# A change to a kernel

A Trainium2 kernel in raw Bass. Each change is traced through the code before it is run; then its result is given, and at the end why.

## The inputs

From the reference program:

~~~python
D_MODEL = 1024
BATCH = 1
SEQ = 256
DEPTH = 2
N_BRANCH = 4
MIX_W = D_MODEL // N_BRANCH
HEAD_DIM = 64
CONV_A_K = 31
NA_HEADS = MIX_W // HEAD_DIM
NA_ROWS = 8
NA_COLS = 16
GRID_W = 64
DIL_HEADS = MIX_W // HEAD_DIM
DIL_PAIRS = ((128, 1), (512, 4), (2048, 16))
SWA_Q_HEADS = MIX_W // HEAD_DIM
SWA_KV_HEADS = SWA_Q_HEADS // 2
SWA_WINDOW = 128
Q_BLOCK = 128
ROPE_THETA = 500000.0
ROPE_DIMS = HEAD_DIM // 4
D_FF = 2816
FFN_CONV_K = 3
EPS = 1e-6
NEG_INF = -1e30
IN_SIZES = (
    N_BRANCH * D_MODEL,
    2 * MIX_W,
    3 * NA_HEADS * HEAD_DIM,
    3 * DIL_HEADS * HEAD_DIM,
    SWA_Q_HEADS * HEAD_DIM,
    2 * SWA_KV_HEADS * HEAD_DIM,
)
N_IN = sum(IN_SIZES)
IN_SPLITS = [int(s) for s in np.cumsum(IN_SIZES)[:-1]]
CTX_LEN = 256
N_MOD = 9
D_MIX = 1024
F_GROUPS = 4
F_GROUP_DIM = 64
F_W = F_GROUPS * F_GROUP_DIM
CONV_HEADS = 4
CONV_HEAD_DIM = 64
CONV_W = CONV_HEADS * CONV_HEAD_DIM
CONV_K = 3
MLA_HEADS = 8
QK_NOPE = 64
QK_ROPE = 32
V_DIM = 64
OFF_F = 0
def setup_inputs(seed=0):
    out = dict(first_inputs(seed))
    for name, value in second_inputs(seed + 1).items():
        if name != "x":
            out[name + "_2"] = value
    return out
def setup_inputs(seed=0):
    import zlib
    import numpy as np
    out = dict(_drawn_inputs(seed))
    spreads = {}
    factors = {'g_mix': 3.826,
     'gate_b': 8.0,
     'a_conv_b': 5.487,
     'a_ln_g': 4.441,
     'a_ln_b': 8.0,
     'na_qn': 8.0,
     'na_kn': 8.0,
     'na_rpb': 3.624,
     'dil_qn': 8.0,
     'dil_kn': 8.0,
     'swa_qn': 8.0,
     'swa_kn': 8.0,
     'swa_sink': 8.0,
     'g_ffn': 2.687,
     'ffn_conv_b': 5.36,
     'ctx_2': 5.291,
     'ffn1_norm_2': 8.0,
     'mix_norm_2': 7.998,
     'q_norm_2': 64.0,
     'w_uq_2': 2.941,
     'kv_norm_2': 64.0,
     'ffn2_norm_2': 64.0,
     'final_norm_2': 8.162}
    for name, (base, spread) in spreads.items():
        noise = np.random.default_rng([zlib.crc32(name.encode()), seed]).standard_normal(out[name].shape)
        drawn = base * np.exp(spread * noise) if base else spread * noise
        out[name] = __import__('jax').numpy.asarray(drawn.astype(out[name].dtype))
    for name, factor in factors.items():
        out[name] = (out[name] * factor).astype(out[name].dtype)
    return out
~~~

## The kernel

This version passes the check below. Parts that the changes do not touch are left out, as marked.

~~~python
from contextlib import ExitStack
import numpy as np
import concourse.bass as bass
from concourse import mybir
ALU = mybir.AluOpType
ACT = mybir.ActivationFunctionType
F32 = mybir.dt.float32
F32R = mybir.dt.float32r
AX_X = mybir.AxisListType.X
P = 128
DEPTH = 2
D = 1024
DC = D // P
SEQ = 256
# ... lines 15 to 23 left out
FC = FF // P
# ... lines 25 to 38 left out
TAPS = (3, 3, 1, 0, 3, 0, 0, 0)
# ... lines 40 to 42 left out
RAW = 4
NEG = -1e30
LAG = {512: 3, 256: 6}
MLA_SCALE = float(NOPE + ROPE) ** -0.5
def table_arrays():
# ... lines 48 to 52 left out
    inv = np.float32(500000.0) ** (-np.arange(0, 16, 2, dtype=np.float32) / np.float32(16))
# ... lines 54 to 73 left out
    inv = (np.float32(1.0) / np.float32(10000.0) ** (np.arange(0, 16, 2, dtype=np.float32) / np.float32(16))).astype(np.float32)
# ... lines 75 to 77 left out
        for half in range(2):
# ... lines 79 to 94 left out
SHARED = ("ident", "ones", "heads")
# ... lines 96 to 106 left out
def plan_stream(A):
# ... lines 108 to 112 left out
    def cols(w, at0, step, width):
# ... lines 114 to 149 left out
        for name, first, width, tiles in (("q01", 1024, 256, 2), ("q2", 1280, 128, 1), ("kv", 1408, 256, 2)):
# ... lines 151 to 168 left out
        p.s0, p.t0 = at_s, t
# ... lines 170 to 182 left out
        p.after = q
# ... lines 184 to 240 left out
def build(nc, A, out, tables, where):
    phases, mod_phases, order = plan_stream(A)
# ... lines 243 to 271 left out
    for r in rows:
        done, n = 0, r.shape[0]
        while done < n:
# ... lines 275 to 278 left out
            else:
                pieces.append((b, p0, take, 0, P, r[done:done + take, :]))
            done += take
        r0 += n
    with ExitStack() as ctx:
        def sem(name):
            return ctx.enter_context(nc.semaphore(name))
        def psum(name, shape):
            return ctx.enter_context(nc.psum_tensor(name, shape, F32))
        def sb_in(scope):
            return lambda name, shape, dt=F32: scope.enter_context(nc.sbuf_tensor(name, shape, dt))
# ... lines 290 to 293 left out
        def lead(behind):
            return [P, (behind - sum(held[1:])) % 512 // 4 or 128]
# ... lines 296 to 299 left out
        sq = sb("sq", [P, 2, 512])
        root = sb("root", [P, 512])
        rstd = sb("rstd", [P, 512])
        few = sb("few", [P, 16])
        inv = sb("inv", [P, 16])
# ... lines 305 to 307 left out
        eps = sb("eps", [P, 1])
# ... lines 309 to 311 left out
        mods = sb("mods", [P, DEPTH, N_MOD * DC, 2])
        mod_gs = sb("mod_gs", [P, DEPTH, 3, DC, 2])
        mod_gates = sb("mod_gates", [P, DEPTH, 3, DC, 2])
        esink = sb("esink", [P, 2, 4])
        sink = sb("sink", [P, DEPTH, 4])
# ... lines 317 to 324 left out
        with ExitStack() as s:
            q = sb_in(s)
            stage = q("stage", [P, 2, D])
            prow = q("prow", [P, row_blocks, P])
        with ExitStack() as s1:
# ... lines 330 to 333 left out
            with ExitStack() as s:
# ... lines 335 to 345 left out
                t1 = q("t1", [P, sum(where[k][1] for k in BLOCK1)])
            with ExitStack() as s:
# ... lines 348 to 354 left out
                cstage = q("cstage", [P, 2, D])
        with ExitStack() as s2:
# ... lines 357 to 360 left out
            h2_lo = q("h2_lo", [P, DC, 512], F32R)
            with ExitStack() as s:
                q = sb_in(s)
                a2_hi = q("a2_hi", [P, FH, 512], F32R)
# ... lines 365 to 370 stand in the diff
                fr = q("fr", [P, 2, 512])
                cb = q("cb", [P, 2, 512])
                u2 = q("u2", [P, 2, 2, SEQ + 2])
                lat = q("lat", [P, 5, 512])
# ... lines 375 to 378 left out
                qrope = q("qrope", [P, 2, 512])
                kn = q("kn", [P, 4, 512])
                v2 = q("v2", [P, 4, 512])
                fab = q("fab", [P, 2, 2, 256])
# ... lines 383 to 389 stand in the diff
        turns = psum("turns", [P, 1024])
        stat = psum("stat", [P, 512])
        op_ = psum("op", [P, 512])
        acc, sp_, (ptp, rotp) = ([b[:, i * 512:(i + 1) * 512] for i in range(2)] for b in (acc2, sp2, turns))
        ident = tab(shared, SHARED, "ident")
        ones = tab(shared, SHARED, "ones")
        heads = tab(shared, SHARED, "heads")
        def pcol(key, c=0):
            a = column[key]
            return par[:, a + c:a + c + 1]
        def pcol_at(key, off, j, i):
            if i is None:
                return pcol(key, off + j)
# ... lines 403 to 408 left out
        s_accfree = sem("s_accfree")
# ... lines 410 to 416 left out
        s_turned = sem("s_turned")
        s_sq = sem("s_sq")
        s_sum = sem("s_sum")
        s_flat = sem("s_flat")
        s_root = sem("s_root")
        s_rstd = sem("s_rstd")
# ... lines 423 to 425 left out
        s_plain = sem("s_plain")
# ... lines 427 to 436 left out
        s_olo = sem("s_olo")
# ... lines 438 to 467 left out
        s_f1e = sem("s_f1e")
        s_f2 = sem("s_f2")
        s_f2hi = sem("s_f2hi")
        s_f2lo = sem("s_f2lo")
# ... lines 472 to 477 stand in the diff
                self.n = {}
            def __call__(self, key, k=0):
                self.n[key] = self.n.get(key, 0) + k
                return self.n[key]
# ... lines 482 to 485 left out
        def norm_x(nseg, gain, hi, lo, bias=None, gain_of=None, split=False):
            def g(c, seg):
                return gain_of(c, seg) if gain_of else pcol(gain, c)
            return dict(chunks=[[(resid(c, s), s * SEQ, SEQ) for s in range(nseg)] for c in range(DC)],
                        width=nseg * SEQ, mat=ones, scale=1.0 / D,
                        jobs=[(resid(c, s), s * SEQ, SEQ, g(c, s), bias(c, s) if bias else None,
# ... lines 492 to 494 left out
        def norm_rows(src, n, width, gain, hi, lo, c0):
            return dict(chunks=[[(src[:, c, 0:width], 0, width)] for c in range(n)],
                        width=width, mat=ones, scale=1.0 / (n * P),
                        jobs=[(src[:, c, 0:width], 0, width, pcol(gain, c), None,
                               hi[:, c0 + c, 0:width], lo[:, c0 + c, 0:width]) for c in range(n)])
# ... lines 500 to 502 left out
        def norm_heads(l, p):
            pair = head_tiles(p)
            w = 256 * (2 if p < 5 else 1)
            return dict(chunks=[[(pair, 0, w)]], width=w, mat=heads, scale=1.0 / DH,
                        jobs=[(pair, 0, w, pcol((qk_gain[p], l)), None, pair, None)])
        def norm_conv(l):
# ... lines 509 to 516 stand in the diff
                for i in range(2):
                    r = [slice(DH * e, DH * e + DH) for e in range(2)]
                    tq, tk = (4 * br + i, 4 * br + 2 + i) if br < 2 else (8 + i, 10)
                    vc = [256 * br + DH * (2 * i + e) if br < 2 else 512 + DH * e for e in range(2)]
                    ch = 2 * (br + 1) + i
                    same = tab(t1, BLOCK1, ("na_bias", "dil_bias", "swa_bias")[br])
                    out_.append(dict(
                        scores=[[(qk[r[e], tq, P * t:P * t + P], qk[r[e], tk, :]) for t in range(2)] for e in range(2)],
                        v=[[v1[:, kt, vc[e]:vc[e] + DH] for kt in range(2)] for e in range(2)],
                        bias=rpb[:, 2 * i:2 * i + 2, :] if br == 0 else
# ... lines 527 to 531 left out
        def pairs_block2(last):
            out_ = []
            def score(h, q0, k0, n):
                r, rr = slice(DH * (h % 2), DH * (h % 2) + DH), slice(ROPE * (h % 4), ROPE * (h % 4) + ROPE)
                return [(qn[r, h // 2, q0:q0 + P], kn[r, h // 2, k0:k0 + n]),
                        (qrope[rr, h // 4, q0:q0 + P], krope[rr, k0:k0 + n])]
            for seg in range(1 if last else 2):
                for i in range(MLA_H // 2):
                    for tiles in (((0,), (1,)) if seg == 0 else ((0, 1),)):
                        q0 = seg * SEQ + P * tiles[0]
                        w = P * len(tiles)
                        out_.append(dict(
# ... lines 544 to 546 left out
                            v=[[v2[:, 2 * seg + kt, VD * (2 * i + e):VD * (2 * i + e) + VD] for kt in range(512 // w)]
                               for e in range(2)],
                            w=w, hi=h2_hi[:, 4 + i, q0:q0 + w], lo=h2_lo[:, 4 + i, q0:q0 + w]))
            return out_
# ... lines 551 to 564 stand in the diff
                          gain_of=lambda c, s: mod_gs[:, l, i, c, s:s + 1], split=l == DEPTH - 1 and i == 1)
        sg_conv = u1[:, :, 0:SEQ]
        def conv_out(k):
            return hf[:, (k - 1) % 2, 0:SEQ]
        def bank_of(ph, j, m, ring=2):
            if ring == 4 and ph.tiles == DC:
                return (acc, sp_)[m // 2 % 2][(ph.t0 + m) % 2]
            return (sp_ if ring == 4 and j % 2 else acc)[(ph.t0 + ph.tiles * j + m) % 2]
        def down_bank(ph, j):
            pairs = (acc, sp_) if ph.name[0] == "1" else (sp_, acc)
# ... lines 575 to 577 left out
        def mod_batches():
            given, free = {}, 0
            for key, us in SITES.items():
                bank = op_ if key[0] == "mid" else stat
                given.update({lu: (bank, e, free) for e, lu in enumerate(us)})
# ... lines 583 to 589 left out
        def _(sp):
            def load(ph, j, g, unit):
                dst = raw[:, g % RAW, 0:ph.el]
                dst = dst.rearrange("p (c n) -> p c n", c=ph.shape[0])
                for where_to, src in ph.parts:
                    sp.dma_start(where_to(dst), src(unit)).then_inc(s_raw[g % RAW], 16)
            def slot_free(g):
# ... lines 597 to 599 left out
                if p.split:
                    sp.wait_ge(s_lo, p.s0 + j + 1)
                else:
                    sp.wait_ge(s_modmm, mod_at(p, j) + 1)
            for ph in phases:
                given = [j for j in range(ph.n) if ph.mods[j]]
                head = min(ph.n, given[-1] + 1 + RAW) if given else 0
                if head == 0 and ph.n > 2 * RAW:
                    for p, j in (order[g - RAW] for g in ph.g[0:RAW]):
                        if not p.split:
                            sp.wait_ge(s_modmm, mod_at(p, j) + 1)
                for j, i in steps(sp, ph.n, head):
                    if i is None:
                        slot_free(ph.g[j])
                        load(ph, j, ph.g[j], j)
                        for l, u in ph.mods[j]:
                            mod = mod_phases[l]
                            slot_free(mod.g[u])
                            load(mod, u, mod.g[u], u)
# ... lines 619 to 627 stand in the diff
            pool.memset(cond[:, :, :], 0.0).then_inc(s_condzero, 1)
            for b, p0, take, c0, c1, src in pieces[1::2]:
                pool.dma_start(prow[p0:p0 + take, b, c0:c1], src).then_inc(s_prow_odd, 16)
            for l in range(DEPTH):
                pool.dma_start(sink[:, l, :], A["swa_sink"][l:l + 1, :].broadcast_to([P, 4])).then_inc(s_sink, 16)
            pool.wait_ge(s_turned, 4 + row_turns)
            a, n = where[BLOCK1[0]][0], t1.shape[1]
            pool.dma_start(t1[:, :], tables[:, a:a + n]).then_inc(s_tab1, 16)
            for l in range(DEPTH):
# ... lines 637 to 642 left out
                for half in range(2):
                    for t in range(2):
                        for h in range(4):
                            r = 2 * t + half
                            off = base.offset + h * RPB_R * RPB_C + (NA_ROWS - 1 - r) * RPB_C + NA_COLS - 1
                            src = bass.AP(tensor=base.tensor, offset=off - (GRID_W - 1), ap=[[1, GRID_W], [RPB_C, 4], [1, GRID_W]])
                            dst = rpb[half * GRID_W:(half + 1) * GRID_W, h, t * 256:(t + 1) * 256]
# ... lines 650 to 666 left out
            pool.wait_ge(s_accfree, by_name[f"1.{DEPTH - 1}.up"].t0)
            pool.dma_start(cstage[:, :, :], A["ctx_2"][0].rearrange("(t p) d -> p t d", p=P)).then_inc(s_cx, 16)
            for l in range(DEPTH):
# ... lines 670 to 675 left out
        def _(pe):
            n = Count()
            def turn(blocks):
                k = n("turn", 1)
                if k > 2:
                    pe.wait_ge(s_turned, k - 2)
                for b, src in enumerate(blocks):
                    r = src.shape[0]
                    ins = pe.transpose((ptp, op_)[k % 2][:, b * P:b * P + r], src, ident[0:r, 0:r])
                ins.then_inc(s_turn, 1)
            def norm(spec):
                if len(spec["chunks"]) == DC:
                    w_ = spec["width"]
                    pe.wait_ge(s_sum, n("sum", DC - 1))
                    if n("norm"):
                        pe.wait_ge(s_flat, n("norm"))
                    if n("mod"):
                        pe.wait_ge(s_modout, n("mod"))
                    pe.matmul(stat[:, 0:w_], spec["mat"], rstd[:, 0:w_], start=True, stop=False)
                    pe.wait_ge(s_sq, n("sq", sum(len(parts) for parts in spec["chunks"])))
                    pe.matmul(stat[:, 0:w_], spec["mat"], sq[:, n("sum") % 2, 0:w_], start=False, stop=True)\
                      .then_inc(s_sum, 1)
                    n("sum", 1)
                    n("norm", 1)
                    return
                for c, parts in enumerate(spec["chunks"]):
                    k = n("sq", len(parts))
                    pe.wait_ge(s_sq, k)
                    if c == 0 and n("norm"):
                        pe.wait_ge(s_flat, n("norm"))
                    if c == 0 and n("mod"):
                        pe.wait_ge(s_modout, n("mod"))
                    pe.matmul(stat[:, 0:spec["width"]], spec["mat"], sq[:, n("sum") % 2, 0:spec["width"]],
                              start=(c == 0), stop=(c == len(spec["chunks"]) - 1)).then_inc(s_sum, 1)
                    n("sum", 1)
                n("norm", 1)
            def unit(name, j, i, hi, lo, width, weights, c0=0, ring=2):
# ... lines 713 to 734 left out
            def first_units(name, hi, lo, width, fresh):
# ... lines 736 to 738 left out
                for step in range(DC + lag):
                    if step < DC:
                        pe.wait_ge(s_hl, n("hl", fresh))
                    for e, k in ((0, step), (1, step - lag)):
# ... lines 743 to 746 left out
                        for m in range(2):
                            bank = bank_of(ph, e, m, 4)[:, 0:width]
                            cols = slice(k * 256 + m * P, k * 256 + m * P + P)
# ... lines 750 to 770 left out
            def values(t, hi, lo, c0, nk, tok, wcols, slot, width):
# ... lines 772 to 774 left out
                cols = slice(tok * P, tok * P + P)
# ... lines 776 to 791 left out
            def head_turn(a):
                b = n("job") + a
                pe.wait_ge(s_prob, b + 1)
                pe.wait_ge(s_pts, b) if b else pe.wait_ge(s_turned, n("turn"))
# ... lines 796 to 800 left out
            def head_weigh(a, job):
                b = n("job") + a
                pe.wait_ge(s_pts, b + 1)
                if b:
                    pe.wait_ge(s_olo, b)
# ... lines 806 to 810 left out
            def flip(l, h):
# ... lines 812 to 817 left out
                pe.matmul(sp_[h % 2][:, :], tab(t1, BLOCK1, "flip"), rpb[:, h, :], start=True, stop=True).then_inc(s_flip, 1)
            def rotate(l, p):
                pe.wait_ge(s_plain, 8 * l + p + 1)
                bank, w = rotp if p == 2 else op_, 512 if p < 5 else 256
                if p == 3:
                    pe.wait_ge(s_turned, n("turn"))
                if p == 4:
                    pe.wait_ge(s_olo, n("job") + 1)
# ... lines 826 to 850 left out
            def pair_weigh(a, job):
                b = n("job") + a
                pe.wait_ge(s_pts, b + 1)
                pe.wait_ge(s_olo, b)
# ... lines 855 to 874 left out
            def gap_mods(name):
                pe.wait_ge(s_flat, n("norm"))
# ... lines 877 to 887 left out
            for l in range(DEPTH):
# ... lines 889 to 921 left out
                for k in range(DC):
                    bank, cols = acc[ph.t0 % 2][:, 0:SEQ], slice(k * 256, k * 256 + P)
# ... lines 924 to 943 left out
                pe.wait_ge(s_flat, n("norm"))
                for lu in SITES["slot", l, 0]:
                    mod_unit(*lu)
                for k in range(1, len(pairs)):
# ... lines 948 to 962 left out
                    if late:
                        pe.wait_ge(s_flat, n("norm"))
# ... lines 965 to 981 left out
                for j in range(BRANCHES):
# ... lines 983 to 985 left out
                    else:
                        pe.wait_ge(s_olo, n("job") - len(pairs) + 2 * br)
# ... lines 988 to 992 left out
                for k in range(DC):
                    pe.wait_ge(s_mixlo, DC * l + k + 1)
                    for m in range(2):
                        cols = slice(k * 256 + m * P, k * 256 + m * P + P)
# ... lines 997 to 1018 left out
            for l in range(DEPTH):
# ... lines 1020 to 1045 left out
                norm(norm_rows(qr, 3, T, ("q_norm_2", l), h2_hi, h2_lo, 4))
                unit(nm + "kr", 0, None, h2_hi, h2_lo, 512, plain(P))
                norm(norm_rows(kvr, 2, 512, ("kv_norm_2", l), h2_hi, h2_lo, 2))
                pe.wait_ge(s_tab2, 16 * (l + 1))
                for seg in range(1 if last else 2):
                    f = n("four")
                    if seg == 0:
                        pe.wait_ge(s_exp, n("job"))
                        pe.wait_ge(s_pts, n("job"))
                        pe.wait_ge(s_turned, n("turn"))
                    for ch in range(2):
                        if f:
                            pe.wait_ge(s_f1e, 2 * f)
                        for nt in range(2):
                            ins = pe.matmul(sp_[ch][:, nt * 256:(nt + 1) * 256],
# ... lines 1061 to 1068 left out
                    for ch in range(2):
                        for nt in range(2):
                            for part, name in enumerate(("dft_c", "dft_s")):
                                ins = pe.matmul(ptp[:, ch * 256:(ch + 1) * 256], fab[:, ch, nt, part * P:(part + 1) * P],
# ... lines 1073 to 1077 left out
                pe.matmul(rotp[:, 0:SEQ], tab(t2, BLOCK2, "rot2"), krope[:, 0:SEQ], start=True, stop=True).then_inc(s_rot, 1)
# ... lines 1079 to 1086 left out
                for m in range(4):
                    t = ph.t0 + m
                    pe.wait_ge(s_accfree, t - 1)
                    for k in range(2):
                        wh, wl = (w[:, s, k * D + m * P:k * D + m * P + P] for w in (whi, wlo))
# ... lines 1092 to 1095 left out
                for tok in range(4):
                    values(ph.t0 + 4 + tok, h2_hi, h2_lo, 2, 2, tok,
                           lambda w, s_, k: w[:, s_, k * D + 512:(k + 1) * D], s, 512)
                pe.wait_ge(s_accfree, by_name[nm + "ukv"].t0)
                pe.wait_ge(s_roped, rope2_done(l, 0))
                for m in range(2):
                    ins = pe.matmul(rotp[:, m * SEQ:(m + 1) * SEQ], tab(t2, BLOCK2, "rot2"), qrope[:, m, 0:SEQ],
# ... lines 1103 to 1111 left out
                pe.wait_ge(s_flat, n("norm"))
# ... lines 1113 to 1122 left out
                        mod_unit(*lu)
                n("job", len(pairs))
                pe.wait_ge(s_olo, n("job"))
                pe.wait_ge(s_c2lo, c2_done(l))
# ... lines 1127 to 1139 stand in the diff
            act.dma_start(stage[:, :, :], A["x"][0].rearrange("(t p) d -> p t d", p=P)).then_inc(s_x, 16)
            act.dma_start(shared[:, :], tables[:, 0:3 * P]).then_inc(s_shared, 16)
            for b, p0, take, c0, c1, src in pieces[0::2]:
                act.dma_start(prow[p0:p0 + take, b, c0:c1], src).then_inc(s_prow, 16)
            def copy(out_, in_, **kw):
                return act.activation(out_, in_, ACT.Copy, **kw)
            def round_next(name, j, i):
                ph = by_name[name]
                to, e = next_unit(ph, j)
                if to is None:
# ... lines 1150 to 1155 left out
            def turned(dst):
                k = n("turn", 1)
                act.wait_ge(s_turn, k)
                src = (ptp, op_)[k % 2]
                w = int(np.prod(dst.shape[1:]))
                src = src[:, 0:w]
                if len(dst.shape) == 3:
                    src = src.rearrange("p (a b) -> p a b", a=dst.shape[1])
                copy(dst, src).then_inc(s_turned, 1)
            def round_ahead(name, j, i):
                if i is not None or j >= 2:
# ... lines 1167 to 1169 left out
            def round_second(ph, part):
                s, slot, half = ph.s0 + 1, ph.g[1] % RAW, ph.el // 2
                cols = slice(part * half, part * half + half)
# ... lines 1173 to 1176 left out
                copy(whi[:, s % 2, cols], raw[:, slot, cols]).then_inc((s_half, s_hi)[part], 1)
            def square(spec, c):
                k = n("sum", 1)
                if k > 2:
                    act.wait_ge(s_sum, k - 2)
                for src, lo_, w in spec["chunks"][c]:
                    act.activation(sq[:, (k - 1) % 2, lo_:lo_ + w], src, ACT.Square).then_inc(s_sq, 1)
            def squares(spec, ready=()):
                for s_, v in ready:
                    act.wait_ge(s_, v)
                for c in range(len(spec["chunks"])):
                    square(spec, c)
            def load_sqrt():
                act.activation(warm[:, :], eps[:, :], ACT.Sqrt)
            def last_square(spec, ph):
# ... lines 1192 to 1195 left out
                take_root(spec)
            def take_root(spec):
                k = n("norm", 1)
                w_ = spec["width"]
                if k == 1:
                    act.wait_ge(s_eps, 1)
                else:
                    act.wait_ge(s_rstd, k - 1)
                act.wait_ge(s_flat, k)
                act.activation(few[:, 0:w_ // 32], root[:, 0:w_].rearrange("p (b r) -> p b r", r=32)[:, :, 0],
                               ACT.Sqrt, bias=eps[:, 0:1], scale=spec["scale"]).then_inc(s_root, 1)
# ... lines 1207 to 1225 left out
            def round_norm(spec):
                for src, lo_, w, g_, b_, hi, lo in spec["jobs"]:
# ... lines 1228 to 1234 left out
                    else:
                        act.activation(hi, v, ACT.Identity, bias=b_).then_inc(s_hh, 1)
# ... lines 1237 to 1240 left out
            def head_exps(a, job):
# ... lines 1242 to 1245 left out
                if job["sink"] is not None:
                    for e in range(2):
                        act.activation(esink[:, b % 2, 2 * e:2 * e + 2], npeak2[:, b % 2, 2 * e:2 * e + 2], ACT.Exp,
                                       bias=job["sink"][e])
# ... lines 1250 to 1267 left out
            def pair_exps(a, job):
# ... lines 1269 to 1273 left out
                for e in range(2):
                    for t in range(job["tiles"]):
                        i = e * job["tiles"] + t
                        ins = act.activation(pr2[:, b % 2, e, t * w:(t + 1) * w],
                                             score_banks(b)[:, e * 512 + t * w:e * 512 + (t + 1) * w], ACT.Exp,
                                             bias=npeak2[:, b % 2, i:i + 1], scale=MLA_SCALE,
# ... lines 1280 to 1294 left out
            copy(whi[:, 0, 0:phases[0].el], raw[:, 0, 0:phases[0].el]).then_inc(s_hi, 1)
            spec = norm_x(1, ("g_mix", 0), h1_hi, h1_lo)
            act.wait_ge(s_turned, 4)
# ... lines 1298 to 1302 left out
            for l in range(DEPTH):
# ... lines 1304 to 1308 left out
                for m in range(2):
                    tile_out(ph.t0 + m, u1[:, m, CONV_PAD:CONV_PAD + SEQ], SEQ, scale=0.5).then_inc(s_accfree, 1)
                for m in range(2):
                    act.wait_ge(s_acc, ph.t0 + 3 + m)
                    act.activation(y1[:, m, :], bank_of(ph, 1, m, 4)[:, 0:SEQ], ACT.Tanh, scale=0.5).then_inc(s_accfree, 1)
                if l == 0:
                    act.wait_ge(s_condzero, 1)
                    act.wait_ge(s_turned, 4 + row_turns)
# ... lines 1317 to 1343 left out
                def gate_out(gate):
                    ph = by_name[nm + "gates"]
                    for m in range(2):
                        t = ph.t0 + 2 * gate + m
                        act.wait_ge(s_acc, t + 1)
                        act.activation(gates[:, 2 * gate + m, :], acc[t % 2][:, 0:SEQ], ACT.Tanh, scale=0.5,
                                       bias=pcol(("gate_b", l), 2 * gate + m)).then_inc(s_accfree, 1)
# ... lines 1351 to 1361 left out
                for k in range(1, len(pairs)):
# ... lines 1363 to 1374 left out
                    if k == 5:
                        act.wait_ge(s_zb, l + 1)
                        act.activation(sg_conv, y1[:, :, :], ACT.Tanh, scale=0.5).then_inc(s_zt, 1)
# ... lines 1378 to 1383 left out
                copy(br_hi[:, 0:2, :], y1[:, :, :], scale=0.5).then_inc(s_yhi, 1)
# ... lines 1385 to 1387 left out
                for c in range(DC):
                    act.wait_ge(s_mix, 12 * l + 5 + c)
                    copy(h1_hi[:, c, :], gates[:, DC * BRANCH_ORDER[0] + c, :], scale=0.5).then_inc(s_mixhi, 1)
# ... lines 1391 to 1396 left out
                for j, i in steps(act, FC, 2):
# ... lines 1398 to 1408 left out
                    for half, dst in enumerate((cg, cu)):
                        act.activation(dst[:, j % 2, :], bank_of(ph, j, half, 4)[:, 0:SEQ], ACT.Identity, scale=wcol(1, half, j, i),
                                       bias=pcol_at(("ffn_conv_b", l), half * FC, j, i)).then_inc(s_cen, 1)
# ... lines 1412 to 1424 left out
                if l == DEPTH - 1:
                    act.wait_ge(s_turned, n("turn"))
# ... lines 1427 to 1432 left out
            for l in range(DEPTH):
                nm = f"2.{l}."
                last = l == DEPTH - 1
                def ffn(name, nseg, spec, s_i, after, after_ph):
# ... lines 1437 to 1456 left out
                    if after_ph is not None:
                        last_square(after, after_ph)
# ... lines 1459 to 1478 left out
                for name, dst, w in (("q01", lambda m: qr[:, m, 0:T], T), ("q2", lambda m: qr[:, 2, 0:T], T),
# ... lines 1480 to 1488 left out
                    if name == "kv":
                        take_root(q_norm)
                round_norm(q_norm)
                take_root(kv_norm)
                for seg in range(nseg):
                    f = n("four", 1)
                    for ch in range(2):
# ... lines 1496 to 1498 left out
                        copy(fab[:, ch, :, :], sp_[ch][:, :].rearrange("p (a b) -> p a b", a=2)).then_inc(s_f1e, 1)
# ... lines 1500 to 1502 left out
                    copy(h2_hi[:, 0:2, seg * SEQ:(seg + 1) * SEQ], ptp[:, :].rearrange("p (a b) -> p a b", a=2))\
# ... lines 1504 to 1533 left out
                if last:
                    ffn(nm + "ffn2", ns, spec, 2, norm_final(), None)
                else:
                    ffn(nm + "ffn2", ns, spec, 2, norm_mod(l + 1, 0, 2), by_name[f"2.{l + 1}.ffn1.up0"])
# ... lines 1538 to 1547 stand in the diff
            def settle():
                dve.drain()
            def rest_next(name, j, i):
                ph = by_name[name]
                to, e = next_unit(ph, j)
                if to is None:
# ... lines 1554 to 1558 left out
            def rest_ahead(name, j, i):
                if i is not None or j >= 2:
# ... lines 1561 to 1563 left out
            def rest_second(ph, part):
                s, slot, half = ph.s0 + 1, ph.g[1] % RAW, ph.el // 2
                cols = slice(part * half, part * half + half)
                if part == 0:
                    dve.wait_ge(s_half, n("half", 1))
                else:
                    dve.wait_ge(s_hi, s + 1)
                ins = dve.tensor_tensor(wlo[:, s % 2, cols], raw[:, slot, cols], f32(whi[:, s % 2, cols]), ALU.subtract)
                if part == 1:
                    ins.then_inc(s_lo, 1)
            def add_square(spec, c):
                w_ = spec["width"]
                squared = n("sq", len(spec["chunks"][c]))
                if c < DC - 1:
                    dve.wait_ge(s_sq, squared)
                    v = sq[:, n("chunk") % 2, 0:w_]
                    settle()
                    if c == 0:
                        dve.tensor_copy(rstd[:, 0:w_], v).then_inc(s_sum, 1)
                    else:
                        dve.tensor_tensor(rstd[:, 0:w_], rstd[:, 0:w_], v, ALU.add).then_inc(s_sum, 1)
                n("chunk", 1)
            def flatten(spec):
                w_ = spec["width"]
                if len(spec["chunks"]) < DC:
                    n("chunk", len(spec["chunks"]))
                    n("sq", sum(len(parts) for parts in spec["chunks"]))
                dve.wait_ge(s_sum, n("chunk"))
                dve.transpose(root[:, 0:w_], stat[:, 0:w_]).then_inc(s_flat, 1)
            def scale_norm(spec, flat=False, second=None):
                k = n("norm", 1)
                w_ = spec["width"]
                if not flat:
                    flatten(spec)
                dve.wait_ge(s_root, k)
                dve.reciprocal(inv[:, 0:w_ // 32], few[:, 0:w_ // 32])
                settle()
                dve.transpose(rstd[:, 0:w_], inv[:, 0:w_ // 32].rearrange("p (b r) -> p b r", r=1)
                              .broadcast_to([P, w_ // 32, 32])).then_inc(s_rstd, 1)
                settle()
                late = None
                def rest(job, k):
                    src, lo_, w, g_, b_, hi, lo = job
                    v = hf[:, (k - 1) % 2, 0:w]
                    dve.wait_ge(s_hh, k)
                    if b_ is None:
                        dve.tensor_tensor(lo, v, f32(hi), ALU.subtract).then_inc(s_hl, 1)
                    else:
                        dve.scalar_tensor_tensor(lo, v, b_, f32(hi), ALU.add, ALU.subtract).then_inc(s_hl, 1)
                for e, job in enumerate(spec["jobs"]):
                    src, lo_, w, g_, b_, hi, lo = job
                    r = rstd[:, lo_:lo_ + w]
                    if second and e == 4:
                        rest_second(second, 1)
                    if lo is None:
                        dve.scalar_tensor_tensor(hi, src, g_, r, ALU.mult, ALU.mult).then_inc(s_plain, 1)
                        continue
                    k = n("hf", 1)
                    if k > 2:
                        dve.wait_ge(s_hl, k - 2)
                    dve.scalar_tensor_tensor(hf[:, (k - 1) % 2, 0:w], src, g_, r, ALU.mult, ALU.mult).then_inc(s_hf, 1)
                    if late:
                        rest(*late)
                    late = (job, k)
                if late:
                    rest(*late)
            def head_peaks(a, job):
# ... lines 1631 to 1633 left out
                dve.scalar_tensor_tensor(both, both, DH ** -0.5, job["bias"], ALU.mult, ALU.add)
# ... lines 1635 to 1642 left out
                else:
                    dve.tensor_scalar(npeak2[:, b % 2, :], peak2[:, b % 2, :], -1.0, None, ALU.mult).then_inc(s_peak, 1)
# ... lines 1645 to 1664 left out
            def head_lo(a, job):
                b = n("job") + a
                dve.wait_ge(s_ohi, b + 1)
                dve.tensor_tensor(job["lo"], op_[:, 0:SEQ], f32(job["hi"]), ALU.subtract).then_inc(s_olo, 1)
# ... lines 1669 to 1681 left out
            def tilt(l, h):
                mask = tab(t1, BLOCK1, "na_bias").rearrange("p (a c) -> p a c", a=1).broadcast_to([P, 8, GRID_W])
                dve.wait_ge(s_flip, 4 * l + h + 1)
                dve.tensor_tensor(rpb[:, h, :].rearrange("p (b c) -> p b c", c=GRID_W),
                                  sp_[h % 2][:, :].rearrange("p (b c) -> p b c", c=GRID_W), mask, ALU.add).then_inc(s_rpbm, 1)
# ... lines 1687 to 1705 left out
            def pair_lo(a, job):
                b = n("job") + a
                dve.wait_ge(s_ohi, b + 1)
                dve.tensor_tensor(job["lo"], op_[:, 0:job["w"]], f32(job["hi"]), ALU.subtract).then_inc(s_olo, 1)
# ... lines 1710 to 1733 left out
            def mod_finish(l, s_i):
# ... lines 1735 to 1740 left out
                dve.tensor_scalar(mod_gates[:, l, s_i, :, :], v[:, (3 * s_i + 2) * DC:(3 * s_i + 3) * DC, :],
                                  1.0 if s_i == 1 else 0.5, None, ALU.mult).then_inc(s_mod, 1)
# ... lines 1743 to 1750 left out
            dve.wait_ge(s_turned, 4 + row_turns)
# ... lines 1752 to 1754 left out
            for l in range(DEPTH):
# ... lines 1756 to 1796 left out
                done = [sum(TAPS)]
# ... lines 1798 to 1818 left out
                for k in range(1, len(pairs)):
# ... lines 1820 to 1847 left out
                    if k == 5:
                        dve.wait_ge(s_zt, l + 1)
                        dve.scalar_tensor_tensor(y1[:, :, :], sg_conv, 1.0, y1[:, :, :], ALU.add, ALU.mult).then_inc(s_ya, 1)
# ... lines 1851 to 1857 left out
                dve.scalar_tensor_tensor(br_lo[:, 0:2, :], y1[:, :, :], 0.5, f32(br_hi[:, 0:2, :]),
                                         ALU.mult, ALU.subtract).then_inc(s_ylo, 1)
                mod_out(("slot", l, len(pairs) - 1))
                n("job", len(pairs))
                def mixed(c):
                    dve.wait_ge(s_mixhi, DC * l + c + 1)
                    dve.scalar_tensor_tensor(h1_lo[:, c, :], gates[:, DC * BRANCH_ORDER[0] + c, :], 0.5, f32(h1_hi[:, c, :]),
                                             ALU.mult, ALU.subtract).then_inc(s_mixlo, 1)
                ph = by_name[nm + "branch"]
                for j in range(BRANCHES):
                    for m in range(DC):
# ... lines 1869 to 1873 left out
                        dve.scalar_tensor_tensor(gate, gate, 1.0, bank_of(ph, j, m, 4)[:, 0:SEQ], ALU.add, ALU.mult).then_inc(s_accfree, 1)
# ... lines 1875 to 1892 left out
                scale_norm(spec, second=by_name[nm + "up"])
                mod_out(("gap", nm + "up"))
                wcol = lambda tap, half, j, i: pcol_at(("ffn_conv_w", l), tap * 2 * FC + half * FC, j, i)
                def value(j):
                    b = j % 2
                    dve.tensor_tensor(af1[:, b, :], sg1[:, b, :], cu[:, b, :], ALU.mult).then_inc(s_af, 1)
                def rest_a(j, i):
                    hi, lo = ((w[:, j, :] if i is None else w[:, bass.ds(i * 4 + j, 1), :].rearrange("p a t -> p (a t)"))
                              for w in (a1_hi, a1_lo))
                    dve.tensor_tensor(lo, af1[:, j % 2, :], f32(hi), ALU.subtract).then_inc(s_alo, 1)
                for j, i in steps(dve, FC, 2):
# ... lines 1904 to 1910 left out
                    if j == FC - 1 and i is None:
# ... lines 1912 to 1914 left out
                    for half, dst in enumerate((cg, cu)):
                        dve.scalar_tensor_tensor(dst[:, b, 1:], bank_of(ph, j, half, 4)[:, 0:SEQ - 1], wcol(0, half, j, i), dst[:, b, 1:],
                                                 ALU.mult, ALU.add)
                    settle()
                    for half, dst in enumerate((cg, cu)):
                        dve.scalar_tensor_tensor(dst[:, b, 0:SEQ - 1], bank_of(ph, j, half, 4)[:, 1:SEQ], wcol(2, half, j, i),
                                                 dst[:, b, 0:SEQ - 1], ALU.mult, ALU.add).then_inc(s_accfree, 1)
# ... lines 1922 to 1927 left out
                for h in range(2):
                    ph = by_name[nm + f"down{h}"]
                    spec = norm_mod(0, 0, 2) if l == DEPTH - 1 else norm_x(1, ("g_mix", l + 1), h1_hi, h1_lo)
# ... lines 1931 to 1938 left out
                rest_second(by_name[f"1.{l + 1}.glu"] if l < DEPTH - 1 else by_name["2.0.ffn1.up0"], 0)
            alo0 = FC * DEPTH
            for l in range(DEPTH):
                nm = f"2.{l}."
                last = l == DEPTH - 1
                def add_gated(t, bank, c, s_i, nseg):
                    dve.wait_ge(s_acc, t + 1)
                    for s in range(nseg):
                        r = resid(c, s)
                        ins = dve.scalar_tensor_tensor(r, bank[:, s * SEQ:(s + 1) * SEQ], mod_gates[:, l, s_i, c, s:s + 1], r,
                                                       ALU.mult, ALU.add)
                    ins.then_inc(s_accfree, 1)
                def ffn(name, nseg, spec, s_i, after, after_ph):
                    scale_norm(spec, second=by_name[name + ".up0"])
                    mod_out(("gap", name + ".up0"))
                    T = nseg * SEQ
                    for h in range(2):
                        base = alo0 + n("up", FH) - FH
                        ph = by_name[f"{name}.up{h}"]
                        def part(w, j, i):
                            return w[:, j, 0:T] if i is None else w[:, bass.ds(i * 4 + j, 1), 0:T].rearrange("p a t -> p (a t)")
                        for j, i in steps(dve, FH, 2):
# ... lines 1961 to 1968 left out
                            dve.tensor_tensor(hi, sg2[:, b, 0:T], bank_of(ph, j, 1, 4)[:, 0:T], ALU.mult).then_inc(s_accfree, 1)
                            dve.tensor_tensor(af2[:, b, 0:T], sg2[:, b, 0:T], bank_of(ph, j, 1, 4)[:, 0:T], ALU.mult)\
                               .then_inc(s_accfree, 1)
                            settle()
                            dve.tensor_tensor(part(a2_lo, j, i), af2[:, b, 0:T], f32(hi), ALU.subtract).then_inc(s_alo, 1)
                        ph = by_name[f"{name}.down{h}"]
                        for j, i in steps(dve, DC):
                            rest_next(f"{name}.down{h}", j, i)
# ... lines 1977 to 1982 stand in the diff
                ffn(nm + "ffn1", 2, norm_mod(l, 0, 2), 0, norm_mod(l, 1, 2), by_name[nm + "in"])
                scale_norm(norm_mod(l, 1, 2), second=by_name[nm + "in"])
                mod_out(("gap", nm + "in"))
                T = SEQ if last else 512
# ... lines 1987 to 1990 left out
                for m in range(2):
# ... lines 1992 to 1995 left out
                    dve.tensor_tensor(u, bank_of(ph, 3, m, 4)[:, 0:T].rearrange("p (s t) -> p s t", s=nseg), u, ALU.mult)\
# ... lines 1997 to 1999 left out
                scale_norm(norm_rows(qr, 3, T, ("q_norm_2", l), h2_hi, h2_lo, 4))
# ... lines 2001 to 2003 left out
                for seg in range(nseg):
                    if seg == nseg - 1:
                        scale_norm(kv_norm, flat=True)
# ... lines 2007 to 2009 left out
                    c = slice(seg * SEQ, (seg + 1) * SEQ)
                    dve.tensor_tensor(h2_lo[:, 0:2, c], ptp[:, :].rearrange("p (a b) -> p a b", a=2),
# ... lines 2012 to 2015 left out
                settle()
                dve.tensor_tensor(hf[:, 0, 0:SEQ], rotp[:, 0:SEQ], sin_, ALU.mult)
                dve.tensor_tensor(kx, kx, cos_, ALU.mult)
                settle()
# ... lines 2020 to 2026 left out
                settle()
                rt = hf[:, 0, :].rearrange("p (a t) -> p a t", a=2)
                dve.tensor_tensor(rt, rotp[:, :].rearrange("p (a t) -> p a t", a=2), b2(sin_), ALU.mult)
                dve.tensor_tensor(qx, qx, b2(cos_), ALU.mult)
                settle()
                dve.tensor_tensor(qx, qx, rt, ALU.add).then_inc(s_roped, 1)
                settle()
# ... lines 2034 to 2036 left out
                def conv(seg, ch):
                    k = n("c2", 1)
                    y = conv_out(k)
                    settle()
                    for tap in range(3):
                        w = pcol(("conv_w_2", l), 2 * tap + ch)
                        u = u2[:, ch, seg, tap:tap + SEQ]
                        if tap == 0:
                            dve.tensor_scalar(y, u, w, None, ALU.mult)
                        else:
                            dve.scalar_tensor_tensor(y, u, w, y, ALU.mult, ALU.add)
                        settle()
                    dve.tensor_tensor(y, y, cb[:, ch, seg * SEQ:(seg + 1) * SEQ], ALU.mult).then_inc(s_c2, 1)
                def conv_lo(seg, ch):
                    k = n("c2lo", 1)
                    dve.wait_ge(s_c2hi, k)
                    c = slice(seg * SEQ, (seg + 1) * SEQ)
# ... lines 2054 to 2078 left out
                        if j == 3:
                            add_square(spec, 6 + m)
                rest_second(by_name[nm + "ffn2.up0"], 0)
                if last:
# ... lines 2083 to 2089 stand in the diff
        'ffn1_w_out_2', 'mix_norm_2', 'w_in_2', 'conv_w_2', 'q_norm_2', 'w_uq_2', 'kv_norm_2', 'w_ukv_2', 'w_out_2',
        'ffn2_norm_2', 'ffn2_w_in_2', 'ffn2_w_out_2', 'final_norm_2']
def kernel(**inputs):
    import concourse.bacc as _bacc
# ... lines 2094 to 2103 left out
    out = nc.dram_tensor("out_0_dram", (1, SEQ, D), F32, kind="ExternalOutput").ap()
# ... lines 2105 to 2107 left out
~~~

## The check

Each version is built for the chip and then run in the instruction-level simulator with its race detector on. The run must end, and the outputs must be finite and agree with the reference within bounds. A version can fail by a data race, a semaphore race, a deadlock, NaN or inf, wrong values, a read of memory that it has not written, or a refusal by the build. The simulator fills memory that was never written with NaN and refuses most reads of bytes that still belong to an earlier tile.

## Change 1, to the kernel above

~~~diff
--- before.py
+++ after.py
@@ -365,6 +365,7 @@
                 a2_lo = q("a2_lo", [P, FH, 512], F32R)
                 sg2 = q("sg2", [P, 2, 512])
                 af2 = q("af2", [P, 2, 512])
+                fin = q("fin", [P, DC, SEQ])
             with ExitStack() as s:
                 q = sb_in(s)
                 t2 = q("t2", [P, sum(where[k][1] for k in BLOCK2)])
@@ -383,7 +384,6 @@
                 prt2 = q("prt2", [P, 2, 2, 512])
             with ExitStack() as s:
                 q = sb_in(s)
-                fin = q("fin", [P, DC, SEQ])
                 ostage = q("ostage", [P, 2, D])
         acc2 = psum("acc", [P, 1024])
         sp2 = psum("scores", [P, 1024])
@@ -472,6 +472,13 @@
         s_c2 = sem("s_c2")
         s_c2hi = sem("s_c2hi")
         s_c2lo = sem("s_c2lo")
+        s_fin = sem("s_fin")
+        s_tok = sem("s_tok")
+        s_tokroot = sem("s_tokroot")
+        s_tokinv = sem("s_tokinv")
+        s_fturn = sem("s_fturn")
+        s_tile_act = sem("s_tile_act")
+        s_tile_dve = sem("s_tile_dve")
         s_out = sem("s_out")
         class Count:
             def __init__(self):
@@ -509,8 +516,7 @@
             return dict(chunks=[[(y1[:, c, :], 0, SEQ)] for c in range(2)], width=SEQ, mat=ones, scale=1.0 / 256,
                         jobs=[(y1[:, c, :], 0, SEQ, pcol(("a_ln_g", l), c), None, y1[:, c, :], None) for c in range(2)])
         def norm_final():
-            return dict(chunks=[[(x[:, c, :], 0, SEQ)] for c in range(DC)], width=SEQ, mat=ones, scale=1.0 / D,
-                        jobs=[(x[:, c, :], 0, SEQ, pcol("final", c), None, fin[:, c, :], None) for c in range(DC)])
+            return dict(chunks=[[(x[:, c, :], 0, SEQ)] for c in range(DC)], width=SEQ)
         def pairs_block1(l):
             out_ = []
             for br in range(3):
@@ -551,14 +557,14 @@
         def score_banks(b):
             return (sp2, acc2)[b % 2]
         row_turns = -(-row_blocks // 4)
-        turned_total = 4 + row_turns + 4 + 4
         def rope_done(l, p):
             return 4 * l + p - 1
         def rope2_done(l, k):
             return 4 * DEPTH + 2 * l + k + 1
         def c2_done(l):
             return sum(2 * (1 if m == DEPTH - 1 else 2) for m in range(l + 1))
-        plain_total = 8 * DEPTH + DC
+        def final_bank(t, half):
+            return ((ptp, rotp), sp_)[t][half]
         def norm_mod(l, i, nseg):
             return norm_x(nseg, None, h2_hi, h2_lo,
                           bias=lambda c, s: mods[:, l, 3 * i * DC + c, s:s + 1],
@@ -619,9 +625,13 @@
                     else:
                         sp.wait_ge(s_lo, sp.snap(i * 4 + (ph.s0 + j - RAW + 1)))
                         load(ph, j, ph.g[j], sp.snap(i * 4 + j))
-            sp.wait_ge(s_turned, turned_total)
-            sp.dma_start(out[0].rearrange("(t p) d -> p t d", p=P), ostage[:, :, :]).then_inc(s_out, 16)
-            sp.wait_ge(s_out, 16)
+            out_rows = out[0].rearrange("(t p) d -> p t d", p=P)
+            for half in range(2):
+                cols = slice(half * 512, half * 512 + 512)
+                for t, done in enumerate((s_tile_act, s_tile_dve)):
+                    sp.wait_ge(done, half + 1)
+                    sp.dma_start(out_rows[:, t, cols], ostage[:, t, cols]).then_inc(s_out, 16)
+            sp.wait_ge(s_out, 64)
         @block.gpsimd
         def _(pool):
             pool.memset(eps[:], EPS).then_inc(s_eps, 1)
@@ -1127,13 +1137,25 @@
                 for j, i in steps(pe, 4):
                     unit(nm + "out", j, i, h2_hi, h2_lo, T, plain(256))
                 ffn(nm + "ffn2", 1 if last else 2, norm_mod(l, 2, 1 if last else 2))
-            norm(norm_final())
-            pe.wait_ge(s_plain, plain_total)
             pe.wait_ge(s_pts, n("job"))
-            pe.wait_ge(s_olo, n("job"))
+            pe.wait_ge(s_accfree, phases[-1].t0 + DC - 2)
+            def final_turn(c):
+                pe.wait_ge(s_fin, c + 1)
+                for t in range(2):
+                    ins = pe.transpose(final_bank(t, c // 4)[:, c % 4 * P:c % 4 * P + P], fin[:, c, t * P:(t + 1) * P], ident)
+                ins.then_inc(s_fturn, 1)
+            for c in range(DC - 2):
+                final_turn(c)
+            pe.wait_ge(s_sum, n("sum", DC - 1))
+            pe.wait_ge(s_flat, n("norm"))
+            pe.wait_ge(s_sq, n("sq", DC))
             for t in range(2):
-                for c in range(0, DC, 4):
-                    turn([fin[:, c + e, t * P:(t + 1) * P] for e in range(4)])
+                cols = slice(t * P, t * P + P)
+                pe.matmul(stat[:, 2 * t:2 * t + 2], rstd[:, cols], ones[:, 0:2], start=True, stop=False)
+                ins = pe.matmul(stat[:, 2 * t:2 * t + 2], sq[:, n("sum") % 2, cols], ones[:, 0:2], start=False, stop=True)
+            ins.then_inc(s_tok, 1)
+            final_turn(DC - 2)
+            final_turn(DC - 1)
         @block.scalar
         def _(act):
             n = Count()
@@ -1538,10 +1560,14 @@
             p_ = phases[-1]
             act.wait_ge(s_accfree, p_.t0 + p_.n * p_.tiles)
             square(norm_final(), DC - 1)
-            take_root(norm_final())
-            for t in range(2):
-                for c in range(0, DC, 4):
-                    turned(ostage[:, t, c * P:(c + 4) * P])
+            act.wait_ge(s_tok, 1)
+            act.wait_ge(s_rstd, n("norm"))
+            act.activation(few[:, 0:4], stat[:, 0:4], ACT.Sqrt, bias=eps[:, 0:1], scale=1.0 / D).then_inc(s_tokroot, 1)
+            act.wait_ge(s_tokinv, 1)
+            for half in range(2):
+                act.wait_ge(s_fturn, 4 * half + 4)
+                act.activation(ostage[:, 0, half * 512:half * 512 + 512], final_bank(0, half), ACT.Identity,
+                               scale=inv[:, 0:1]).then_inc(s_tile_act, 1)
         @block.vector
         def _(dve):
             n = Count()
@@ -1977,6 +2003,9 @@
                             if h == 1 and j:
                                 add_square(after, j - 1)
                             add_gated(ph.t0 + j, down_bank(ph, j), j, s_i, nseg)
+                            if h == 1 and after_ph is None:
+                                settle()
+                                dve.tensor_scalar(fin[:, j, :], x[:, j, :], pcol("final", j), None, ALU.mult).then_inc(s_fin, 1)
                     add_square(after, DC - 1)
                     if after_ph is not None:
                         rest_second(after_ph, 0)
@@ -2083,7 +2112,13 @@
                     ffn(nm + "ffn2", ns, spec, 2, norm_final(), None)
                 else:
                     ffn(nm + "ffn2", ns, spec, 2, norm_mod(l + 1, 0, 2), by_name[f"2.{l + 1}.ffn1.up0"])
-            scale_norm(norm_final())
+            dve.wait_ge(s_tokroot, 1)
+            dve.reciprocal(inv[:, 0:4], few[:, 0:4]).then_inc(s_tokinv, 1)
+            settle()
+            for half in range(2):
+                dve.wait_ge(s_fturn, 4 * half + 4)
+                dve.tensor_scalar(ostage[:, 1, half * 512:half * 512 + 512], final_bank(1, half), inv[:, 2:3], None,
+                                  ALU.mult).then_inc(s_tile_dve, 1)
 _INS = ['x', 'g_mix', 'w_in', 'gate_b', 'a_conv_w', 'a_conv_b', 'a_ln_g', 'a_ln_b', 'na_qn', 'na_kn', 'na_rpb',
         'dil_qn', 'dil_kn', 'swa_qn', 'swa_kn', 'swa_sink', 'w_branch', 'w_out', 'g_ffn', 'w_up', 'ffn_conv_w',
         'ffn_conv_b', 'w_down', 'c_2', 'ctx_2', 'c_ctx_2', 'w_mod_2', 'b_mod_2', 'ffn1_norm_2', 'ffn1_w_in_2',
~~~

### Trace

1. Hunks in order.
 - `fin` [P,8,256] moves from the third scope of `s2` to the end of the `a2_hi` scope. `ostage` becomes first in the third scope.
 - Seven semaphores are added.
 - `norm_final` loses `mat`, `scale` and `jobs`.
 - `turned_total` and `plain_total` go, and `final_bank` arrives (banks ptp, rotp, sp_[0], sp_[1]).
 - SP sends four output DMAs on `s_out`.
 - The PE tail becomes `final_turn` plus [P,2] sums in `stat`.
 - The ACT tail becomes a sqrt into `few[:, 0:4]` and scaled copies of t=0.
 - DVE writes `fin` in the last down loop, then does a reciprocal into `inv[:, 0:4]` and scaled copies of t=1.

2. Space. FH = 11. The first scope was 2*22528 + 4096 + 4096 = 53248 B and is now 61440 B with `fin` at 53248. The printed part of the second scope is fr 4096, cb 4096, u2 4128, lat 10240, qrope 4096, kn 8192, v2 8192, fab 4096, prt2 8192 = 55328 B, plus t2 and lines 375 to 378. `qn` is read in four chunks up to column 512 (8192 B if it is allocated there), which would give at least 63520 B. The peak would then stay in the second scope. The total itself is left out.

3. Does early `fin` hit live data? It is written during 2.1.ffn2.down1. Inside its own scope it lies after `af2`, so PE may still read `a2_hi` and `a2_lo`. At its old address it would have covered `a2_hi`, so the move is needed. It overlays second-scope buffers whose last uses precede ffn2. PE reads of those come before the down matmuls, and the Trainium skill's page "TensorE: Matmul & The Clock Gate" says matmuls complete in program order. `dve.wait_ge(s_acc, t + 1)` in `add_gated` therefore covers them. The t2 DMA was awaited by `pe.wait_ge(s_tab2, 16 * (l + 1))`. This closes.

4. `ostage` now lies over `a2_hi` chunks 0 to 3. ACT and DVE write it only after `s_fturn` >= 4, whose increment sits on a PE transpose behind every down matmul. DVE wrote `a2_hi`, and PE read it after that. This closes.

5. Writing `fin`. For j=0: `add_gated` writes x[:,0,:] (nseg is 1 in the last layer), `settle()` drains, and `tensor_scalar` writes `fin[:, 0, :]` with `s_fin` = 1. At j=4, `s_fin` = 5. At j=7, `s_fin` = 8. The drain answers the VectorE page's warning about a same-engine read after write. Is `after_ph is None` met anywhere else? Only the last ffn2 call passes None. j must be a Python number here, because `add_gated(ph.t0 + j, ...)` and `add_square(after, j - 1)` use it statically. The gain `pcol("final", j)` is the same [P,1] column as before.

6. PE turns against the down banks. For block 2, `down_bank` picks from `(sp_, acc)`; its final lines 575 to 577 are left out. `pe.wait_ge(s_accfree, phases[-1].t0 + DC - 2)` means units 0 to 5 are consumed, since `add_gated` increments once per unit. With pairs alternating sp_, acc, sp_, acc, units 6 and 7 sit in acc, so sp_ is free. The `(sp_, acc)` order fits that alternation, but the index is not printed.

7. ptp and rotp. Probability turns are covered by `pe.wait_ge(s_pts, n("job"))`. DVE readers of rotp (the rope products) and ptp (the DFT rests) are earlier in DVE order than `s_fin` = 1, which `final_turn(0)` awaits. ACT's DFT copies from ptp precede the pair exponentials whose products `s_pts` counts. The removed `s_olo` wait protected `op_`, which the tail no longer writes.

8. Transpose contents. c=0 goes to ptp[:,0:128] and sp_[0][:,0:128]; c=3 to columns 384:512; c=4 to rotp and sp_[1] from 0; c=7 to their last quarter. Each bank is fully written by four transposes, and nothing there accumulates. The increment on the second transpose covers both through PE order.

9. Sum of squares. DVE adds chunks 0 to 6 in `rstd`, giving seven `s_sum` increments; PE waits for `n("sum", DC - 1)`. ACT's chunk 7 has k = S+8 and writes `sq[:, (S+7) % 2]`, while PE reads `sq[:, n("sum") % 2]` with n = S+7. These are the same slot. `s_sq` adds 8 for eight one-part chunks, as `n("sq", DC)` does. The matmul is `rstd[:, cols].T @ ones[:, 0:2]`: K=128, M=128 tokens, N=2, all fp32, so each token gets its sum.

10. Do the two groups in `stat` spoil each other? Group t=0 finishes before t=1 issues its `start=True`. The PSUM page says that flag clears bits over the bank and leaves data, so columns 0:2 survive and 2:4 are correct. Columns 0:4 are all written before `s_tok`.

11. Is `stat` free without the dropped `s_modout` wait? The flatten reader is covered by `s_flat`. Any `mod_out` at a gap or slot is earlier in DVE order than the `s_fin` increments, and PE has waited for `s_fin` >= 6 by then. This closes.

12. ACT `few`: DVE's last reciprocal read it before incrementing `s_rstd`, and ACT waits for `n("norm")`, the number of roots taken. Scale is 1.0/D and bias is `eps`, as in the old norm. DVE's reciprocal waits for `s_tokroot`. Its increment sits on the reciprocal, so ACT reads `inv[:, 0:1]` safely, and DVE reads `inv[:, 2:3]` after `settle()`. Pointer scale with Identity has the legal form already used with `wcol`.

13. Bank conflicts in the tail. ACT reads ptp and DVE reads sp_[0] once `s_fturn` >= 4 while PE may write rotp and sp_[1] for c=6,7. These are different banks. Half 1 waits for 8. ACT reads `stat` only after the last `stat` matmul, and later PE turns avoid it.

14. Cycle check. PE's first six turns need DVE j=5, which needs ACT squares up to chunk 4 and down matmuls already issued. ACT's chunk 7 needs `s_sum` = S+6 and the final `s_accfree`, both from DVE. Then `s_tok`, `s_tokroot`, `s_tokinv` follow. PE's last turns need `s_fin` 7 and 8 only. No cycle appears.

15. Output. SP waits for `s_tile_act` and `s_tile_dve` at 1 then 2, each counted by one engine. Four DMAs of [128,512] add 64 and the only wait is for 64, so the shared-semaphore warning on partial counts does not apply. All of `ostage` and `out` is covered.

16. `norm_final` without `mat`, `scale` or `jobs`: the printed users (`square`, `add_square`) read `chunks` and `width` only; `last_square` is skipped for None. Values are x*gain transposed, times 1/sqrt(mean+eps), as before.

17. No fault is found. The riskiest new access is the early transpose into sp_ during the last down units. It is closed by `pe.wait_ge(s_accfree, phases[-1].t0 + DC - 2)`, given the alternation whose last lines are left out. The forecast is a pass.

Verdict before the run: it passes the check (chance of passing: 87 in 100).

### Result

The version passed the check.

## Why change 1 passed

A near version failed with a data race:

~~~text
RaceCondition: Single-core race (core 0)
WRITE(fin) without proper synchronization with prior op READ(a2_hi) which is PE instruction #16891, but this WRITE is only synchronized with PE instructions through #16888.
Prior Instruction I-17493 :  PE Matmult out=[dt.float32@scores_set+512:[[1024, 128], [1, 256]]] in=[dt.float32r@a2_hi_set:[[5632, 128], [1, 256]], dt.float32r@wlo_set+2048:[[4096, 128], [1, 128]]] start_tensor_calc=False stop_tensor_calc=False tile_size=(128, 128) tile_position=(0, 0) 
[cut]
~~~

From that version to this one:

~~~diff
--- before.py
+++ after.py
@@ -366,4 +366,5 @@
                 sg2 = q("sg2", [P, 2, 512])
                 af2 = q("af2", [P, 2, 512])
+                fin = q("fin", [P, DC, SEQ])
             with ExitStack() as s:
                 q = sb_in(s)
@@ -384,5 +385,4 @@
             with ExitStack() as s:
                 q = sb_in(s)
-                fin = q("fin", [P, DC, SEQ])
                 ostage = q("ostage", [P, 2, D])
         acc2 = psum("acc", [P, 1024])
~~~

The easiest place to break is the address of `fin`. DVE now writes it inside the last down loop: `dve.tensor_scalar(fin[:, j, :], x[:, j, :], pcol("final", j), None, ALU.mult).then_inc(s_fin, 1)`. At that point `add_gated` has waited only for `s_acc` of unit j. PE may already be running the matmuls of later units, and those read `a2_hi` again.

The declaration `fin = q("fin", [P, DC, SEQ])` after `af2` keeps this right. It puts `fin` 53248 B into the scope, past `a2_hi`, `a2_lo`, `sg2` and `af2`. In the near version `fin` came first in the scope with `ostage`, so its 8192 B lay over chunks 0 to 3 of `a2_hi`. The message shows this: WRITE(fin) is ordered with PE only through #16888, while #16891, a matmul into `scores_set+512`, reads `a2_hi` from offset 0. The two versions differ only in that placement.

`ostage` now takes the address at the scope's start. It is safe because its writers wait for `s_fturn`, whose increments sit on PE transposes issued after every down matmul. The deciding rule comes from the message and the code: where one engine overwrites bytes that another engine reads through an overlapping buffer, the writer needs a wait that covers the last reader. The Trainium skill's TensorE page adds that matmuls complete in program order.

The trace in hindsight. The forecast was right. Step 3 decided it: "At its old address it would have covered `a2_hi`, so the move is needed." The near run confirms it. Step 4 closes the matching risk for `ostage`. Recounted: 53248 B, 61440 B, 55328 B and 63520 B all hold, as do the `s_sum` counts and the `sq` slot. Step 17 ranked the transposes into `sp_` as riskiest, while the near version broke at `fin`. Step 6 rested on the left-out end of `down_bank`, and step 2 on left-out buffers. The pass settles both for the simulator: the build found space and the race detector reported no conflict. A chip was not run.

To carry over. When a write into a buffer is moved earlier, into a loop whose matmuls still read another scope's buffers, work out which bytes the two scopes share and check that the writer waits for the last reader, or that the buffer lies past everything still live.
